# A change to a kernel

A Trainium2 kernel in Tile for eight cores. Each change is traced through the code before it is run; then its result is given, and at the end why.

## The inputs

From the reference program:

~~~python
D_MODEL = 1024
BATCH = 1
SEQ = 1024
DEPTH = 1
CHUNK = 64
N_META = 16
N_SB_HEADS = 8
SB_HEAD_DIM = 64
SB_WIDTH = N_SB_HEADS * SB_HEAD_DIM
CONV_CHANNELS = 512
CONV_KERNEL = 31
MIX_WIDTH = SB_WIDTH + CONV_CHANNELS
IN_COLS = 3 * SB_WIDTH + 2 * CONV_CHANNELS
D_FF = ((8 * D_MODEL // 3 + 255) // 256) * 256
QUERY_BLOCK = 128
EPS = 1e-6
kernel_name = "hybrid_stickbreak_conformer_conv_block"
_drawn_inputs = setup_float32
def setup_float32(seed: int = 0) -> dict:
    key = jax.random.key(0)
    ks = jax.random.split(key, 16)
    f32 = jnp.float32
    nrm = lambda k, shape, s: jax.random.normal(k, shape, f32) * s
    return {
        "x": jax.random.normal(ks[0], (BATCH, SEQ, D_MODEL), f32),
        "meta_tokens": nrm(ks[1], (N_META, D_MODEL), 1.0),
        "mix_norm_g": 1.0 + nrm(ks[2], (DEPTH, D_MODEL), 0.02),
        "w_in": nrm(ks[3], (DEPTH, D_MODEL, IN_COLS), D_MODEL ** -0.5),
        "conv_dw_w": nrm(ks[4], (DEPTH, CONV_KERNEL, CONV_CHANNELS), CONV_KERNEL ** -0.5),
        "conv_dw_b": nrm(ks[5], (DEPTH, CONV_CHANNELS), 0.02),
        "conv_ln_g": 1.0 + nrm(ks[6], (DEPTH, CONV_CHANNELS), 0.02),
        "conv_ln_b": nrm(ks[7], (DEPTH, CONV_CHANNELS), 0.02),
        "w_out": nrm(ks[8], (DEPTH, MIX_WIDTH, D_MODEL), MIX_WIDTH ** -0.5),
        "ffn_norm_g": 1.0 + nrm(ks[9], (DEPTH, D_MODEL), 0.02),
        "w_gate": nrm(ks[10], (DEPTH, D_MODEL, D_FF), D_MODEL ** -0.5),
        "w_up": nrm(ks[11], (DEPTH, D_MODEL, D_FF), D_MODEL ** -0.5),
        "w_down": nrm(ks[12], (DEPTH, D_FF, D_MODEL), D_FF ** -0.5),
        "final_norm_g": 1.0 + nrm(ks[13], (D_MODEL,), 0.02),
    }
def setup_float32(seed=0):
    import zlib
    import numpy as np
    out = dict(_drawn_inputs(seed))
    spreads = {}
    factors = {'mix_norm_g': 4.137,
     'conv_dw_b': 3.813,
     'conv_ln_g': 15.863,
     'conv_ln_b': 36.056,
     'ffn_norm_g': 4.37,
     'final_norm_g': 20.543}
    for name, (base, spread) in spreads.items():
        noise = np.random.default_rng([zlib.crc32(name.encode()), seed]).standard_normal(out[name].shape)
        drawn = base * np.exp(spread * noise) if base else spread * noise
        out[name] = __import__('jax').numpy.asarray(drawn.astype(out[name].dtype))
    for name, factor in factors.items():
        out[name] = (out[name] * factor).astype(out[name].dtype)
    return out
def setup_inputs():
    return {k: jnp.asarray(v).astype(jnp.bfloat16) for k, v in setup_float32(0).items()}
~~~

## The kernel

This version passes the check below.

~~~python
import concourse.bass as bass
import concourse.tile as tile
from concourse import mybir
from concourse.kernels.custom_comms.mesh import tile_mesh_alltoall_device
from concourse.libnrt import PhysicalAddress, get_dma_mask_from_physical
from concourse.replica_groups import logical_to_physical_core_id
BF = mybir.dt.bfloat16
F32 = mybir.dt.float32
AF = mybir.ActivationFunctionType
OP = mybir.AluOpType
GROUPS = [list(range(8))]
EPS = 1e-6
D = 1024
KT = 8
NT = 1040
FF = 2816
NEG = -1.0e30
def input_shard_spec():
    ax = ("core_a", "core_b", "hbm")
    return {
        "x": (None, ax, None),
        "conv_dw_w": (None, None, ax),
        "conv_dw_b": (None, ax),
    }
def kernel(tc, ins, outs):
    nc = tc.nc
    out = outs[0]
    x = ins["x"][0]
    meta = ins["meta_tokens"]
    SZ = 190 * 1024
    with tc.sbuf_pool(name="s", bufs=1) as sp, tc.psum_pool(name="ps", bufs=1) as psum:
        WG, WU, WD, WO = 0, 45056, 90112, 135168
        R2 = WO + 16384
        class Region:
            def __init__(self, base, end):
                self.at, self.end = base, end
            def size(self, shape, dt):
                n = 1
                for k in shape[1:]:
                    n *= k
                n *= 4 if dt == F32 else 2
                return -(-n // 32) * 32
            def tile(self, shape, dt, name):
                n = self.size(shape, dt)
                t = sp.tile(shape, dt, name=name, offset=self.at, bufs=1)
                self.at += n
                assert self.at <= self.end, (name, self.at)
                return t
            def later(self, shape, dt, name):
                at = self.at
                self.at += self.size(shape, dt)
                assert self.at <= self.end, (name, self.at)
                return lambda: sp.tile(shape, dt, name=name, offset=at, bufs=1)
            def ring(self, shape, dt, name, bufs):
                n = self.size(shape, dt)
                base = self.at
                self.at += n * bufs
                assert self.at <= self.end, (name, self.at)
                cnt = [0]
                def get():
                    i = cnt[0]
                    cnt[0] += 1
                    return sp.tile(shape, dt, name=f"{name}_{i}", offset=base + (i % bufs) * n)
                return get
        C = Region(R2, SZ)
        xown = C.tile([128, D], BF, "xown")
        ident = C.tile([128, 128], BF, "ident")
        ones = C.tile([128, 128], BF, "ones")
        mhalf = C.tile([128, 1], F32, "mhalf")
        scr = C.tile([128, 2], F32, "scr")
        gf = C.tile([128, 8], F32, "gf")
        lngf = C.tile([128, 4], F32, "lngf")
        lnbf = C.tile([128, 4], F32, "lnbf")
        glb = C.tile([128, D], BF, "glb")
        apk = C.tile([128, 4, 128], BF, "apk")
        cmx = C.tile([128, 4, 128], BF, "cmx")
        R3 = C.at
        B = Region(R3, SZ)
        A = Region(WD, WD + 45056)
        hm = [B.tile([128, 2, 128], BF, f"hm{i}") for i in range(4)]
        hall = [B.tile([128, 2, NT], BF, f"hall{i}") for i in range(4)]
        win = B.tile([128, KT, 5, 64], BF, "win")
        MT = B.at
        mt = B.tile([16, D], BF, "mt")
        mxs = B.tile([16, D], BF, "mxs")
        f32ring = B.ring([128, 512], F32, "f32", 4)
        print("proj end", B.at, SZ, flush=True)
        junk = sp.tile([128, D], BF, name="junk", offset=WD + 36000)
        xs = sp.tile([128, D], BF, name="xs", offset=WD + 38048)
        qT = A.tile([128, D], BF, "qT")
        kT = A.tile([128, NT], BF, "kT")
        tri = A.tile([128, 128], BF, "tri")
        hmeta = A.tile([128, KT, 16], BF, "hmeta")
        nones = A.tile([128, 128], BF, "nones")
        nident = A.tile([128, 128], BF, "nident")
        mask = A.tile([128, 128], BF, "mask")
        mask8 = A.tile([128, 16], BF, "mask8")
        vsb = A.tile([128, 9, 64], BF, "vsb")
        mgs = A.tile([128, 16], F32, "mgs")
        mtg = A.tile([64, 16], F32, "mtg")
        U = A.tile([128, 15 + NT // 2], BF, "U")
        sw = A.tile([128, 16, 2, 64], BF, "sw")
        i2 = A.tile([128, 64], BF, "i2")
        dw = A.tile([31, 2, 64], BF, "dw")
        gm = A.tile([128, KT], BF, "gm")
        gmr = A.tile([KT, 128], BF, "gmr")
        cr = A.tile([16, 128], BF, "cr")
        w2 = A.tile([128, 32], BF, "w2")
        dwb = A.tile([128, 1], BF, "dwb")
        dwbf = A.tile([128, 1], F32, "dwbf")
        sm = A.tile([128, 8], F32, "sm")
        sm2 = A.tile([128, 8], F32, "sm2")
        st6 = A.tile([128, 6], F32, "st6")
        mv = A.tile([128, 4], F32, "mv")
        apay = A.tile([128, 8, 64], BF, "apay")
        arecv = A.tile([128, 8, 64], BF, "arecv")
        cn = A.tile([128, 512], BF, "cn")
        make_SP = A.later([128, 5120], BF, "SP")
        make_LB = A.later([128, 4736 + 8 * 112], BF, "LB")
        make_C = A.later([128, 3680], BF, "C")
        print("att end", A.at, WD + 45056, flush=True)
        wo = sp.tile([128, KT, D], BF, name="wo", offset=WO)
        wg = sp.tile([128, KT, FF], BF, name="wg", offset=WG)
        wu = sp.tile([128, KT, FF], BF, name="wu", offset=WU)
        chunks = [(i * 512, min(512, FF - i * 512)) for i in range(6)]
        ET = mybir.EngineType
        region = tc.manual_schedule()
        region.__enter__()
        if True:
            uses = {}
            def bank(name, shape, dt, *banks):
                k = uses.get(banks, 0)
                uses[banks] = k + 1
                return psum.tile(shape, dt, name=f"{name}_{banks[0]}_{k}", offset=2048 * banks[k % len(banks)])
            qk = [bank("qk", [128, 512], F32, g) for g in range(2)]
            ccp = [bank("cc", [128, 512], F32, 2 + g) for g in range(2)]
            def rstd(dst, tmp, src, n):
                nc.gpsimd.tensor_scalar(tmp, src, EPS, None, op0=OP.add)
                nc.gpsimd.tensor_tensor(out=dst, in0=tmp, in1=mhalf[:n], op=OP.pow)
            wos = ins["w_out"][0].rearrange("(kt p) n -> p kt n", p=128)
            wgs = ins["w_gate"][0].rearrange("(kt p) n -> p kt n", p=128)
            wus = ins["w_up"][0].rearrange("(kt p) n -> p kt n", p=128)
            wlist = []
            for kt in (4, 5, 6, 7, 0, 1, 2, 3):
                wlist.append((wo[:, kt], wos[:, kt], wo[:, kt, 0:1]))
            for (o, n) in chunks:
                for dst, src in ((wg, wgs), (wu, wus)):
                    step = 4 if n < 512 else 1 if o < 1536 else 2
                    for k in range(0, KT, step):
                        wlist.append((dst[:, k : k + step, o : o + n], src[:, k : k + step, o : o + n], dst[:, k, o : o + 1]))
            wpos = [0]
            def weights(upto):
                for d, s, _ in wlist[wpos[0] : upto]:
                    nc.sync.dma_start(out=d, in_=s)
                wpos[0] = max(wpos[0], upto)
            def hold(src, copy):
                g = wlist[wpos[0]][2]
                copy(g[0 : src.shape[0]], src)
            with tc.collective(replica_groups=GROUPS, shared_outs=[h[:] for h in hall], sems=4) as cc:
                nc.sync.dma_start(out=xown[:], in_=x[:, :])
                nc.scalar.dma_start(out=mt[:], in_=meta[:, :])
                nc.scalar.dma_start(out=gmr[:], in_=ins["mix_norm_g"][0].rearrange("(kt p) -> kt p", p=128))
                pid = nc.sync.partition_id()
                win_src = ins["w_in"][0].rearrange("(kt p) (f e) -> p kt f e", p=128, f=5)
                def load_win(f):
                    nc.sync.dma_start(out=win[:, :, f], in_=win_src[:, :, f, bass.ds(pid * 64, 64)])
                for f in (0, 1, 3, 4):
                    load_win(f)
                nc.sync.dma_start(out=cr[0:4], in_=ins["conv_ln_g"][0].rearrange("(j p) -> j p", p=128))
                nc.sync.dma_start(out=cr[4:8], in_=ins["conv_ln_b"][0].rearrange("(j p) -> j p", p=128))
                nc.sync.dma_start(out=cr[8:16], in_=ins["ffn_norm_g"][0].rearrange("(kt p) -> kt p", p=128))
                nc.vector.memset(apay[:], 0.0)
                nc.vector.memset(scr[:], 0.0)
                nc.vector.memset(mhalf[:], -0.5)
                nc.vector.memset(ones[:], 1.0)
                nc.vector.memset(nones[:], -1.0)
                nc.vector.memset(mask[:], 0.0)
                nc.vector.memset(w2[:], 0.0)
                nc.vector.memset(U[:, 0:15], 0.0)
                nc.vector.memset(qT[64:128], 0.0)
                nc.vector.memset(kT[64:128], 0.0)
                nc.vector.memset(mask8[:], 0.0)
                nc.scalar.activation(scr[:, 1:2], scr[:, 0:1], AF.Tanh)
                nc.gpsimd.memset(ident[:], 1.0)
                nc.gpsimd.affine_select(ident[:], ident[:], pattern=[[1, 128]], compare_op=OP.is_equal, fill=0.0, base=0, channel_multiplier=-1)
                for k in range(2):
                    nc.gpsimd.dma_start(out=dw[:, k], in_=ins["conv_dw_w"][0])
                dwb_src = ins["conv_dw_b"][0].rearrange("(c o) -> c o", o=1)
                nc.gpsimd.dma_start(out=dwb[0:64], in_=dwb_src, allow_slow_non_contiguous=True)
                nc.scalar.activation(junk[:, 0:576], xown[:, 0:576], AF.Square, scale=1.0 / 32.0, accum_out=sm[:, 0:1])
                nc.vector.scalar_tensor_tensor(junk[:, 576:1024], in0=xown[:, 576:1024], scalar=1.0 / 1024.0, in1=xown[:, 576:1024], op0=OP.mult, op1=OP.mult, accum_out=sm[:, 3:4])
                nc.vector.scalar_tensor_tensor(sm[:, 1:2], in0=sm[:, 0:1], scalar=EPS, in1=sm[:, 3:4], op0=OP.add, op1=OP.add)
                nc.gpsimd.tensor_tensor(out=sm[:, 2:3], in0=sm[:, 1:2], in1=mhalf[:], op=OP.pow)
                nc.scalar.activation(mxs[:], mt[:], AF.Square, scale=1.0 / 32.0, accum_out=sm2[:16, 0:1])
                rstd(sm2[:16, 2:3], sm2[:16, 1:2], sm2[:16, 0:1], 16)
                warm = bank("warm", [128, 512], F32, 4)
                def warmup(n):
                    for _ in range(n):
                        nc.tensor.matmul(warm[:], lhsT=apay[:, 0:2].rearrange("p a b -> p (a b)"), rhs=apay[:].rearrange("p a b -> p (a b)"), start=True, stop=True)
                warmup(7)
                gmp = bank("gmp", [128, KT], BF, 5)
                nc.tensor.transpose(gmp[:], gmr[:], ident[0:KT, 0:KT])
                nc.vector.tensor_copy(gm[:], gmp[:])
                warmup(2)
                for q in range(4):
                    s = slice(q * 256, q * 256 + 256)
                    nc.vector.tensor_scalar(xs[:, s], xown[:, s], sm[:, 2:3], None, op0=OP.mult)
                for q in range(4):
                    hp = bank("hp", [128, 2, 128], BF, 6, 7)
                    for k in range(2):
                        kt = q * 2 + k
                        nc.tensor.transpose(hp[:, k], xs[:, kt * 128 : (kt + 1) * 128], ident[:])
                    nc.vector.tensor_tensor(out=hm[q][:], in0=hp[:], in1=gm[:, 2 * q : 2 * q + 2].unsqueeze(2).broadcast_to([128, 2, 128]), op=OP.mult)
                if True:
                    for q in range(4):
                        cc.remote_dma_broadcast_einops(hall[q][:, :, 16:NT], hm[q][:], remote_sem=cc.sems[q], repeat="R p k t -> S p k (R t)")
                    nc.vector.tensor_copy(win[:, 0, 2, 0:1], hm[3][:, 0, 0:1])
                    load_win(2)
                    nc.sync.dma_start(out=dwb[64:128], in_=dwb_src, allow_slow_non_contiguous=True)
                    weights(32)
                    warmup(6)
                    nc.scalar.mul(mxs[:], mt[:], sm2[:16, 2:3])
                    mp = bank("mp", [128, KT, 16], BF, 5)
                    for kt in range(KT):
                        nc.tensor.transpose(mp[:, kt], mxs[:, kt * 128 : (kt + 1) * 128], ident[:16, :16])
                    wt = bank("wt", [128, 32], BF, 4)
                    crp = bank("crp", [128, 16], BF, 7)
                    nc.tensor.transpose(crp[:], cr[:], ident[0:16, 0:16])
                    nc.tensor.transpose(wt[:, 0:31], dw[:].rearrange("j a c -> j (a c)"), ident[0:31, 0:31])
                    nc.vector.tensor_tensor(out=hmeta[:], in0=mp[:], in1=gm[:].unsqueeze(2).broadcast_to([128, KT, 16]), op=OP.mult)
                    nc.vector.tensor_scalar(lngf[:], crp[:, 0:4], 0.5, None, op0=OP.mult)
                    nc.vector.tensor_scalar(lnbf[:], crp[:, 4:8], 0.5, None, op0=OP.mult)
                    nc.vector.tensor_copy(gf[:], crp[:, 8:16])
                    nc.vector.tensor_copy(i2[0:64], ident[0:64, 0:64])
                    nc.vector.tensor_copy(i2[64:128], ident[64:128, 64:128])
                    nc.vector.tensor_scalar(w2[0:64, 1:32], wt[0:64, 0:31], 0.5, None, op0=OP.mult)
                    nc.vector.tensor_scalar(w2[64:128, 0:31], wt[64:128, 0:31], 0.5, None, op0=OP.mult)
                    nc.gpsimd.affine_select(mask[:], mask[:], pattern=[[1, 128]], compare_op=OP.is_gt, fill=NEG, base=0, channel_multiplier=-1)
                    nc.gpsimd.tensor_scalar(nident[:], ident[:], -1.0, None, op0=OP.mult)
                    nc.gpsimd.memset(tri[:], -1.0)
                    nc.gpsimd.affine_select(tri[:], tri[:], pattern=[[-1, 128]], compare_op=OP.is_gt, fill=0.0, base=0, channel_multiplier=1)
                    nc.gpsimd.affine_select(mask8[:], mask8[:], pattern=[[0, 16]], compare_op=OP.is_ge, fill=NEG, base=-112, channel_multiplier=1)
                    nc.gpsimd.affine_select(mask8[:], mask8[:], pattern=[[1, 16]], compare_op=OP.is_gt, fill=NEG, base=112, channel_multiplier=-1)
                    for p2 in range(2):
                        st = 1 - p2
                        w2v = w2[:].rearrange("p (d two) -> p d two", two=2)[:, :, st : st + 1]
                        nc.gpsimd.tensor_tensor(
                            out=sw[:, :, p2, :],
                            in0=i2[:].unsqueeze(1).broadcast_to([128, 16, 64]),
                            in1=w2v.broadcast_to([128, 16, 64]),
                            op=OP.mult,
                        )
                    for q in range(4):
                        cc.wait_inc(cc.sems[q], 16, acquire=[hall[q][:]])
            for q in range(4):
                nc.vector.tensor_copy(hall[q][:, :, 0:16], hmeta[:, 2 * q : 2 * q + 2])
            def hpos(kt, lo, n):
                return hall[kt // 2][:, kt % 2, lo : lo + n]
            def wcol(kt, f):
                return win[:, kt, f : f + 2].rearrange("p a b -> p (a b)")
            def mm(out_, kt, f, rhs):
                nc.tensor.matmul(out_, lhsT=wcol(kt, f), rhs=rhs, start=kt == 0, stop=kt == KT - 1)
            def gate(g, a, t, n, s0):
                nc.scalar.activation(t, g, AF.Tanh, scale=0.5)
                def mul():
                    for p in range(2):
                        nc.vector.scalar_tensor_tensor(
                            U[p * 64 : (p + 1) * 64, 15 + s0 : 15 + s0 + n // 2],
                            in0=t.rearrange("c (s two) -> c s two", two=2)[:, :, p],
                            scalar=1.0,
                            in1=a.rearrange("c (s two) -> c s two", two=2)[:, :, p],
                            op0=OP.add,
                            op1=OP.mult,
                        )
                return mul
            def project_conv(g, lo, hi):
                for kt in range(lo, hi):
                    mm(ccp[g][:], kt, 3, hpos(kt, 16 + 512 * g, 512))
            def project_qk(lo, hi):
                for g in (1, 0):
                    for kt in range(lo, hi):
                        mm(qk[g][:], kt, 0, hpos(kt, 16 + 512 * g, 512))
            mq = bank("mq", [128, 3, 64], F32, 5)
            for q in range(4):
                for g in range(2):
                    if q == 3:
                        project_conv(g, 2 * q, 2 * q + 2)
                project_qk(2 * q, 2 * q + 2)
                if q == 0:
                    for kt in range(KT):
                        mm(mq[:, 0, 0:16], kt, 0, hmeta[:, kt])
                    for kt in range(KT):
                        mm(mq[:, 2, 0:16], kt, 3, hmeta[:, kt])
                for g in range(2):
                    if q < 3:
                        project_conv(g, 2 * q, 2 * q + 2)
            nc.vector.tensor_copy(kT[0:64, 0:16], mq[64:128, 0, 0:16])
            nc.vector.tensor_copy(mgs[:], mq[:, 2, 0:16])
            mul_m = gate(mgs[64:128], mgs[0:64], mtg[:], 16, 0)
            t0_, t1_ = f32ring(), f32ring()
            mul_0 = gate(ccp[0][64:128], ccp[0][0:64], t0_[0:64], 512, 8)
            mul_1 = gate(ccp[1][64:128], ccp[1][0:64], t1_[0:64], 512, 264)
            mul_m()
            vp = bank("vp", [128, 8, 64], F32, 7)
            def project_v(r):
                d = vp[:, r] if r < 8 else vq[:]
                for kt in range(KT):
                    nc.tensor.matmul(d, lhsT=hpos(kt, min(128 * r, NT - 128), 128), rhs=win[:, kt, 2], start=kt == 0, stop=kt == KT - 1)
            nc.scalar.copy(qT[0:64, 512:1024], qk[1][0:64])
            nc.scalar.activation(scr[:, 1:2], scr[:, 0:1], AF.Softplus)
            nc.vector.tensor_copy(kT[0:64, 528:1040], qk[1][64:128])
            nc.vector.tensor_copy(kT[0:64, 16:528], qk[0][64:128])
            mul_0()
            mul_1()
            vq = bank("vq", [128, 64], F32, 3)
            nc.gpsimd.tensor_copy(dwbf[:], dwb[:])
            cpay = sp.tile([64, 8, 128], BF, name="cpay", offset=MT)
            crecv = sp.tile([64, 8, 128], BF, name="crecv", offset=MT + 2048)
            SP, LB, CC = make_SP(), make_LB(), make_C()
            groups = [[(1, 8), (1, 7), (1, 6)], [(1, 5)], [(1, 4)], [(1, 3)], [(1, 2)], [(1, 1)], [(1, 0)], [(0, 4), (0, 3), (0, 2)], [(0, 1)], [(0, 0)]]
            def first(h, m):
                return max(128 * m - 16, 512 * h)
            where = {}
            at = 0
            for b, members in enumerate(groups):
                o = 0
                for h, m in members:
                    n = 512 * h + 512 - first(h, m)
                    pad = 112 if first(h, m) == 128 * m - 16 else 0
                    if pad:
                        nc.gpsimd.memset(LB[:, at : at + pad], 0.0)
                    where[h, m] = (b, o, n, at + pad)
                    o += n
                    at += pad + n
            def piece(m):
                b, o, n, _ = where[m]
                return SP[:, b * 512 + o : b * 512 + o + n]
            def lb(m):
                _, _, n, at = where[m]
                return LB[:, at : at + n]
            later = {}
            at = 0
            for h in (1, 0):
                top = 4 * h + 4
                later[h, top] = piece((h, top))
                for m in range(top - 1, 0, -1):
                    n = where[h, m][2]
                    later[h, m] = CC[:, at : at + n]
                    at += n
            on_act = (3, 4, 5, 6)
            def scores(b):
                z = bank("z", [128, 512], F32, 4, 5, 6)
                ops = []
                for h, m in groups[b]:
                    _, o, n, _ = where[h, m]
                    f = first(h, m)
                    k0 = min(128 * m, NT - 128)
                    ops.append((z[:, o : o + n], kT[:, k0 : k0 + 128], qT[:, f : f + n]))
                    skip = f - (128 * m - 16)
                    if skip < 128:
                        e = min(128 - skip, n)
                        ops.append((z[:, o : o + e], ident[:], mask8[:] if m == 8 else mask[:, skip : skip + e]))
                for k, (d, l, r) in enumerate(ops):
                    nc.tensor.matmul(d, lhsT=l, rhs=r, start=k == 0, stop=k == len(ops) - 1)
                w = sum(where[m][2] for m in groups[b])
                if b in on_act:
                    (m,) = groups[b]
                    nc.scalar.activation(piece(m), z[:], AF.Softplus, scale=0.125)
                    nc.scalar.activation(lb(m), z[:], AF.Softplus, scale=-0.125)
                    return
                s32 = f32ring()
                nc.scalar.activation(s32[:, :w], z[:, :w], AF.Softplus, scale=0.125)
                if b == 0:
                    nc.scalar.copy(qT[0:64, 0:512], qk[0][0:64])
                nc.gpsimd.tensor_copy(SP[:, 512 * b : 512 * b + w], s32[:, :w])
                for m in groups[b]:
                    _, o, n, _ = where[m]
                    nc.vector.scalar_tensor_tensor(lb(m), in0=z[:, o : o + n], scalar=0.125, in1=s32[:, o : o + n], op0=OP.mult, op1=OP.subtract)
                for h, m in groups[b]:
                    _, o, n, _ = where[h, m]
                    if (h, m + 1) in where and m and n > where[h, m + 1][2]:
                        e = n - where[h, m + 1][2]
                        nc.gpsimd.tensor_copy(later[h, m][:, :e], s32[:, o : o + e])
            def add_later(h, m):
                n, n1 = where[h, m][2], where[h, m + 1][2]
                nc.vector.tensor_tensor(out=later[h, m][:, n - n1 : n], in0=piece((h, m))[:, n - n1 : n], in1=later[h, m + 1], op=OP.add)
            on_dve = (4, 5, 6)
            def weigh(b):
                p = bank("p", [128, 512], F32, 0, 1, 5, 6, 4)
                ops = []
                for h, m in groups[b]:
                    _, o, n, _ = where[h, m]
                    d = p[:, o : o + n]
                    ops.append((d, tri[:], piece((h, m))))
                    if b not in on_dve:
                        ops.append((d, nident[:] if b in on_act else ident[:], lb((h, m))))
                    if (h, m + 1) in later:
                        n1 = where[h, m + 1][2]
                        ops.append((p[:, o + n - n1 : o + n], nones[:], later[h, m + 1]))
                for k, (d, l, r) in enumerate(ops):
                    nc.tensor.matmul(d, lhsT=l, rhs=r, start=k == 0, stop=k == len(ops) - 1)
                if b in on_dve:
                    (m,) = groups[b]
                    t = f32ring()
                    nc.vector.tensor_tensor(out=t[:], in0=p[:], in1=lb(m), op=OP.subtract if b in on_act else OP.add)
                    nc.scalar.activation(lb(m), t[:], AF.Exp)
                    return
                for m in groups[b]:
                    _, o, n, _ = where[m]
                    nc.scalar.activation(lb(m), p[:, o : o + n], AF.Exp)
            def values(av, i):
                h = i // 4
                for m in range(i + 2):
                    c = where[h, m][3] - first(h, m) + 128 * i
                    nc.tensor.matmul(av, lhsT=LB[:, c : c + 128], rhs=vsb[:, m], start=m == 0, stop=m == i + 1)
            def conv(cv, lo, hi):
                for d in range(lo, hi):
                    nc.tensor.matmul(cv[:], lhsT=sw[:, d].rearrange("p a b -> p (a b)"), rhs=U[:, d + 8 : d + 8 + 512], start=d == 0, stop=d == 15)
            def conv_send(cv):
                for p in range(2):
                    nc.scalar.activation(
                        cpay[:].rearrange("c r (s two) -> c (r s) two", two=2)[:, :, p],
                        cv[p * 64 : (p + 1) * 64],
                        AF.Identity,
                        bias=dwbf[p * 64 : (p + 1) * 64],
                    )
                weights(50)
                tile_mesh_alltoall_device(tc, crecv[:], cpay[:], replica_groups=GROUPS)
            def conv_norm():
                ct = bank("ct", [128, 512], BF, 3)
                for c in range(8):
                    nc.tensor.transpose(ct[:, c * 64 : (c + 1) * 64], crecv[:, c], ident[0:64, 0:64])
                nc.vector.bn_stats(st6[:], ct[:])
                nc.vector.bn_aggr(mv[:, 0:2], st6[:])
                rstd(mv[:, 3:4], mv[:, 2:3], mv[:, 1:2], 128)
                return ct
            def conv_affine(ct):
                nc.vector.scalar_tensor_tensor(mv[:, 2:3], in0=mv[:, 0:1], scalar=-1.0, in1=mv[:, 3:4], op0=OP.mult, op1=OP.mult)
                nc.vector.tensor_scalar(cn[:], ct[:], mv[:, 3:4], mv[:, 2:3], op0=OP.mult, op1=OP.add)
            def conv_back():
                ctb = bank("ctb", [128, 4, 128], BF, 2)
                for j in range(4):
                    nc.tensor.transpose(ctb[:, j], cn[:, j * 128 : (j + 1) * 128], ident[:])
                return ctb
            def conv_silu(ctb):
                y, th = f32ring(), f32ring()
                for j in range(4):
                    nc.vector.tensor_scalar(y[:, j * 128 : (j + 1) * 128], ctb[:, j], lngf[:, j : j + 1], lnbf[:, j : j + 1], op0=OP.mult, op1=OP.add)
                nc.scalar.activation(th[:], y[:], AF.Tanh)
                def last():
                    nc.vector.scalar_tensor_tensor(cmx[:].rearrange("p a b -> p (a b)"), in0=th[:], scalar=1.0, in1=y[:], op0=OP.add, op1=OP.mult)
                return last
            def out_residual(m):
                nc.tensor.matmul(ho[m // 4][:, m % 4], lhsT=xown[:, m * 128 : (m + 1) * 128], rhs=ident[:], start=m % 4 == 0, stop=False)
            def out_conv(m):
                hm = ho[m // 4][:, m % 4]
                cs = slice(m * 128, (m + 1) * 128)
                for j in range(4):
                    nc.tensor.matmul(hm, lhsT=wo[:, 4 + j, cs], rhs=cmx[:, j], start=False, stop=False)
            cv = bank("cv", [128, 512], F32, 2)
            cv = bank("cv", [128, 512], F32, 2)
            fills = [lambda r=r: project_v(r) for r in range(5)]
            fills += [lambda d=d: conv(cv, d, d + 1) for d in range(16)]
            fills += [lambda r=r: project_v(r) for r in range(5, 9)]
            def fill(n):
                for _ in range(n):
                    if fills:
                        fills.pop(0)()
            adds = {0: [(1, 7), (1, 6)], 1: [(1, 5)], 2: [(1, 4)], 3: [(1, 3)], 4: [(1, 2)], 5: [(1, 1)], 7: [(0, 3), (0, 2)], 8: [(0, 1)]}
            fill(4)
            prev = None
            for b, n in ((0, 1), (1, 0), (2, 3), (3, 4), (4, 4), (5, 5), (6, 1), (7, 1), (8, 1), (9, 1)):
                scores(b)
                for h, j in adds.get(prev, ()):
                    add_later(h, j)
                prev = b
                fill(n)
                if b == 7:
                    conv_send(cv)
            nc.scalar.activation(scr[:, 1:2], scr[:, 0:1], AF.Exp)
            nc.vector.tensor_copy(vsb[:, 0:8], vp[:])
            nc.vector.tensor_copy(vsb[:, 8], vq[:])
            for b in (0, 1, 2, 3, 4):
                weigh(b)
            ct = conv_norm()
            weigh(5)
            conv_affine(ct)
            for b in (6, 7):
                weigh(b)
            ctb = conv_back()
            weigh(8)
            silu_last = conv_silu(ctb)
            silu_last()
            weigh(9)
            nc.scalar.activation(scr[:, 1:2], scr[:, 0:1], AF.Silu)
            for h, pb in ((1, 7), (0, 3)):
                av = bank("av", [128, 4, 64], F32, pb)
                for i in range(4 * h + 3, 4 * h - 1, -1):
                    values(av[:, i - 4 * h], i)
                nc.vector.tensor_copy(apay[:, 4 * h : 4 * h + 4], av[:])
            hold(apay[:, 0, 0:1], nc.vector.tensor_copy)
            tile_mesh_alltoall_device(tc, arecv[:], apay[:], replica_groups=GROUPS)
            ho = [bank("ho", [128, 4, 128], F32, 5 + i) for i in range(2)]
            for m in range(8):
                out_residual(m)
            for m in range(4):
                out_conv(m)
            ap = bank("ap", [128, 4, 128], BF, 0)
            for j in range(4):
                nc.tensor.transpose(ap[:, j], arecv[:, 2 * j : 2 * j + 2].rearrange("p a b -> p (a b)"), ident[:])
            nc.vector.tensor_copy(apk[:], ap[:])
            for m in range(4, 8):
                out_conv(m)
            weights(len(wlist))
            F = Region(R3, SZ)
            hT = F.tile([128, 8, 128], BF, "hT")
            hTr = F.tile([128, 8, 128], BF, "hTr")
            sq = F.tile([128, 8, 128], BF, "sq")
            aT = F.tile([128, 22, 128], BF, "aT")
            oL = F.tile([128, 512], BF, "oL")
            oR = F.tile([128, 512], BF, "oR")
            t0 = F.tile([128, 768], F32, "t0")
            junk2 = F.tile([128, 512], BF, "junk2")
            ms = F.tile([128, 4], F32, "ms")
            ms3 = F.tile([128, 6], F32, "ms3")
            rs = F.tile([128, 128], F32, "rs")
            re = F.tile([128, 128], F32, "re")
            idf = F.tile([128, 128], F32, "idf")
            gr = F.ring([128, 4, 128], F32, "gs", 2)
            slr = F.ring([128, 4, 128], F32, "sl", 2)
            ur = F.ring([128, 4, 128], F32, "us", 2)
            for m in range(8):
                hm = ho[m // 4][:, m % 4]
                for j in range(4):
                    nc.tensor.matmul(hm, lhsT=wo[:, j, m * 128 : (m + 1) * 128], rhs=apk[:, j], start=False, stop=j == 3 and m % 4 == 3)
                if m % 4 == 3:
                    nc.vector.tensor_tensor(out=hT[:, m - 3 : m + 1], in0=ho[m // 4][:], in1=gf[:, m - 3 : m + 1].unsqueeze(2).broadcast_to([128, 4, 128]), op=OP.mult)
                    nc.scalar.activation(sq[:, m - 3 : m + 1], ho[m // 4][:], AF.Square, scale=1.0 / 32.0)
                    nc.scalar.copy(hTr[:, m - 3 : m + 1], ho[m // 4][:])
        if True:
            wd = sp.tile([128, 22, D], BF, name="wd", offset=WD)
            wds = ins["w_down"][0].rearrange("(f p) n -> p f n", p=128)
            nc.sync.dma_start(out=glb[:], in_=ins["final_norm_g"].rearrange("(o n) -> o n", o=1).broadcast_to([128, D]))
            quarters = [(0, 512, 2), (512, 256, 4), (768, 256, 4)]
            for o, n, step in quarters:
                for f in range(0, 22, step):
                    e = min(22, f + step)
                    nc.sync.dma_start(out=wd[:, f:e, o : o + n], in_=wds[:, f:e, o : o + n])
            def up(ci):
                o, n = chunks[ci]
                nf = n // 128
                g = bank("g", [128, 4, 128], F32, 2, 3)
                u = bank("u", [128, 4, 128], F32, 0, 1)
                for kt in range(KT):
                    for f in range(nf):
                        nc.tensor.matmul(g[:, f], lhsT=wg[:, kt, o + f * 128 : o + f * 128 + 128], rhs=hT[:, kt], start=kt == 0 and f == 0, stop=kt == KT - 1 and f == nf - 1)
                if ci == 0:
                    ss = bank("ss", [128, 2, 128], F32, 4)
                    for m in range(8):
                        nc.tensor.matmul(ss[:, 0, 0:1], lhsT=sq[:, m], rhs=ones[:, 0:1], start=m == 0, stop=m == 7)
                    nc.vector.tensor_scalar(ms[:, 2:3], ss[:, 0, 0:1], EPS, None, op0=OP.add)
                    nc.gpsimd.tensor_tensor(out=ms[:, 3:4], in0=ms[:, 2:3], in1=mhalf[:], op=OP.pow)
                    nc.vector.tensor_copy(re[:], ms[:, 3:4].broadcast_to([128, 128]))
                    nc.vector.tensor_copy(idf[:], ident[:])
                for kt in range(KT):
                    for f in range(nf):
                        nc.tensor.matmul(u[:, f], lhsT=wu[:, kt, o + f * 128 : o + f * 128 + 128], rhs=hT[:, kt], start=kt == 0 and f == 0, stop=kt == KT - 1 and f == nf - 1)
                if ci == 0:
                    nc.tensor.matmul(ss[:, 1], lhsT=re[:], rhs=idf[:], start=True, stop=True)
                    nc.vector.tensor_copy(rs[:], ss[:, 1])
                gs, sl, us = gr(), slr(), ur()
                rb = rs[:].unsqueeze(1).broadcast_to([128, nf, 128])
                nc.vector.tensor_tensor(out=gs[:, :nf], in0=g[:, :nf], in1=rb, op=OP.mult)
                nc.scalar.activation(sl[:, :nf], gs[:, :nf], AF.Silu)
                nc.vector.tensor_tensor(out=us[:, :nf], in0=u[:, :nf], in1=rb, op=OP.mult)
                nc.vector.tensor_tensor(out=aT[:, ci * 4 : ci * 4 + nf], in0=us[:, :nf], in1=sl[:, :nf], op=OP.mult)
            for ci in range(6):
                up(ci)
            root = nc.partition_id(engines=[ET.SP, ET.Activation])
            dn = [bank("dn", [128, n], F32, 5 + i) for i, (_, n, _) in enumerate(quarters)]
            nc.scalar.activation(scr[:, 1:2], mhalf[:], AF.Abs_reciprocal_sqrt)
            for i, (o, n, _) in enumerate(quarters):
                for m in range(n // 128):
                    nc.tensor.matmul(dn[i][:, m * 128 : (m + 1) * 128], lhsT=hTr[:, o // 128 + m], rhs=ident[:], start=m == 0, stop=False)
                for f in range(22):
                    nc.tensor.matmul(dn[i][:], lhsT=aT[:, f], rhs=wd[:, f, o : o + n], start=False, stop=f == 21)
                nc.scalar.activation(junk2[:, :n], dn[i][:], AF.Square, scale=1.0 / 32.0, accum_out=ms3[:, i : i + 1])
                if i < 2:
                    nc.vector.tensor_tensor(out=t0[:, o : o + n], in0=dn[i][:], in1=glb[:, o : o + n], op=OP.mult)
                if i == 1:
                    nc.vector.scalar_tensor_tensor(ms3[:, 3:4], in0=ms3[:, 0:1], scalar=EPS, in1=ms3[:, 1:2], op0=OP.add, op1=OP.add)
            nc.scalar.activation(ms3[:, 4:5], ms3[:, 2:3], AF.Abs_reciprocal_sqrt, bias=ms3[:, 3:4])
            nc.vector.tensor_scalar(oL[:], t0[:, 0:512], ms3[:, 4:5], None, op0=OP.mult)
            nc.scalar.mul(oR[:, 0:256], t0[:, 512:768], ms3[:, 4:5])
            nc.vector.scalar_tensor_tensor(oR[:, 256:512], in0=dn[2][:], scalar=ms3[:, 4:5], in1=glb[:, 768:1024], op0=OP.mult, op1=OP.mult)
            nc.sync.dma_start(out=out[0, 0:128, 0:512], in_=oL[:])
            nc.scalar.dma_start(out=out[0, 0:128, 512:1024], in_=oR[:])
            parts = [oL, oR]
            every = [sp.tile([128, 7, 512], BF, name=f"every{i}", offset=WO + 7168 * i) for i in range(2)]
            with tc.collective(replica_groups=GROUPS, shared_outs=[e[:] for e in every], sems=14) as cc:
                for arm in tc.SwitchCoreId([mybir.EngineType.Pool], n=128):
                    rank = arm.logical % 8
                    first = arm.logical - rank
                    to = logical_to_physical_core_id(first, arm.node_id_4)
                    if rank:
                        pa = PhysicalAddress.from_phys(to, node_id=arm.node_id_4)
                        for i in range(2):
                            cc.remote_dma(
                                every[i][:, rank - 1],
                                parts[i][:],
                                remote_sem=cc.sems[i * 7 + rank - 1],
                                pid=pa.pnc,
                                routing_id=pa.rid,
                                dma_engine_mask=get_dma_mask_from_physical(int(arm) % 128, to),
                            )
                    else:
                        cc.wait_entry_barrier(synchronizes=[e[:] for e in every])
                        for i in range(2):
                            for r in range(1, 8):
                                src = logical_to_physical_core_id(first + r, arm.node_id_4)
                                n = bin(get_dma_mask_from_physical(src, to)).count("1")
                                cc.wait_inc(cc.sems[i * 7 + r - 1], n, acquire=[every[i][:, r - 1]])
            with tc.If(root == 0):
                for i in range(2):
                    for r in range(1, 8):
                        eng = nc.sync if r % 2 else nc.scalar
                        eng.dma_start(out=out[0, r * 128 : (r + 1) * 128, i * 512 : (i + 1) * 512], in_=every[i][:, r - 1])
            region.__exit__(None, None, None)
~~~

## The check

Each version is built for the chip and then run in the instruction-level simulator with its race detector on. The run must end, and the outputs must be finite and agree with the reference within bounds. A version can fail by a data race, a semaphore race, a deadlock, NaN or inf, wrong values, a read of memory that it has not written, or a refusal by the build. The simulator fills memory that was never written with NaN and refuses most reads of bytes that still belong to an earlier tile. Tile gives a tile its slot at its first write; tiles of one tag take their slots in the order in which the code first writes them, while other ready work may be reordered; a deadlock over slots is found when the kernel is built.

## Change 1, to the kernel above

~~~diff
--- before.py
+++ after.py
@@ -347,7 +347,7 @@
                     n = where[h, m][2]
                     later[h, m] = CC[:, at : at + n]
                     at += n
-            on_act = (3, 4, 5, 6)
+            on_act = (3, 4)
             def scores(b):
                 z = bank("z", [128, 512], F32, 4, 5, 6)
                 ops = []
@@ -469,29 +469,26 @@
             adds = {0: [(1, 7), (1, 6)], 1: [(1, 5)], 2: [(1, 4)], 3: [(1, 3)], 4: [(1, 2)], 5: [(1, 1)], 7: [(0, 3), (0, 2)], 8: [(0, 1)]}
             fill(4)
             prev = None
-            for b, n in ((0, 1), (1, 0), (2, 3), (3, 4), (4, 4), (5, 5), (6, 1), (7, 1), (8, 1), (9, 1)):
+            for b, n in ((0, 1), (1, 0), (2, 1), (3, 3), (4, 3), (5, 2), (6, 2), (7, 2), (8, 2), (9, 5)):
                 scores(b)
                 for h, j in adds.get(prev, ()):
                     add_later(h, j)
                 prev = b
                 fill(n)
-                if b == 7:
-                    conv_send(cv)
             nc.scalar.activation(scr[:, 1:2], scr[:, 0:1], AF.Exp)
+            conv_send(cv)
+            for b in (0, 1, 2, 3, 4, 5):
+                weigh(b)
+            nc.vector.tensor_copy(vsb[:, 8], vq[:])
+            ct = conv_norm()
+            weigh(6)
             nc.vector.tensor_copy(vsb[:, 0:8], vp[:])
-            nc.vector.tensor_copy(vsb[:, 8], vq[:])
-            for b in (0, 1, 2, 3, 4):
-                weigh(b)
-            ct = conv_norm()
-            weigh(5)
             conv_affine(ct)
-            for b in (6, 7):
-                weigh(b)
+            weigh(7)
+            weigh(8)
             ctb = conv_back()
-            weigh(8)
+            weigh(9)
             silu_last = conv_silu(ctb)
-            silu_last()
-            weigh(9)
             nc.scalar.activation(scr[:, 1:2], scr[:, 0:1], AF.Silu)
             for h, pb in ((1, 7), (0, 3)):
                 av = bank("av", [128, 4, 64], F32, pb)
@@ -500,6 +497,7 @@
                 nc.vector.tensor_copy(apay[:, 4 * h : 4 * h + 4], av[:])
             hold(apay[:, 0, 0:1], nc.vector.tensor_copy)
             tile_mesh_alltoall_device(tc, arecv[:], apay[:], replica_groups=GROUPS)
+            silu_last()
             ho = [bank("ho", [128, 4, 128], F32, 5 + i) for i in range(2)]
             for m in range(8):
                 out_residual(m)
~~~

### Trace

1. The hunks in order.
   - `on_act` shrinks from `(3, 4, 5, 6)` to `(3, 4)`. This touches `scores(5)`, `scores(6)`, `weigh(5)`, `weigh(6)`, the ring `f32`, `SP`, `LB` and z banks 4, 5, 6.
   - The fill counts per block change. This touches `vp` (bank 7), `vq` (bank 3) and `cv` (bank 2).
   - `conv_send(cv)` moves from after block 7 to after the loop. This touches `cpay`, `crecv`, `weights(50)` and the first all-to-all.
   - The `vsb` copies, `conv_norm`, `conv_affine`, `conv_back` and `conv_silu` move among the `weigh` calls. This touches banks 2, 3, 7 and `mv`, `cn`.
   - `silu_last()` moves behind the second all-to-all. This touches `y`, `th` and `cmx`.

2. Does the sign of `lb` stay consistent for blocks 5 and 6? Before, `scores` wrote `Softplus(-0.125 z)`, which is positive, and `weigh` used `OP.subtract`. Now blocks 5 and 6 reach `in0=z, scalar=0.125, in1=s32, op0=OP.mult, op1=OP.subtract`, giving 0.125z − softplus(0.125z) = −softplus(−0.125z). Both blocks are in `on_dve = (4, 5, 6)`, where `op=OP.subtract if b in on_act else OP.add` now selects add. The value is the same. Block 4 stays in both sets and still subtracts; block 3 still uses `nident`; blocks 7 to 9 use `ident`.

3. Do the new operands obey the engine rules? `scalar_tensor_tensor` reads one PSUM tensor, `z`, and one SBUF tensor, `s32`. The Trainium skill page on PSUM allows a VectorE instruction one tensor input from PSUM, so this is legal. `nc.gpsimd.tensor_copy(SP[...], s32[...])` stays in SBUF, which GpSimd can reach. ScalarE reads z first, and VectorE needs ScalarE's `s32`, so the two reads of one bank cannot overlap.

4. Are all bytes of `later` still written? Its head is copied only if `n > where[h, m + 1][2]`. For (1, 1), `first` = max(112, 512) = 512 and n = 512; (1, 2) also has 512, so no copy is wanted. For (1, 0) the condition `and m` is false. The block that needs a head in the single groups is (1, 4): 512 against 400 for (1, 5), so e = 112, in block 2, which was never in `on_act`. `add_later(1, 1)` runs after `scores(6)` and reads `piece((1, 1))`, now written by GpSimd earlier in program order. Tile tracks that dependency.

5. The ring `f32` has four slots. `t0_` takes 0 and `t1_` takes 1. Then `s32` of blocks 0, 1, 2, 5, 6, 7, 8, 9 takes 2, 3, 0, 1, 2, 3, 0, 1. The `t` tiles of `weigh(4)`, `weigh(5)`, `weigh(6)` take 2, 3, 0, then `y` takes 1 and `th` takes 2. Is any tile read after its successor is written? Slot 1: `t1_` is last read by `mul_1()` before `scores(0)`; block 5's `s32` is finished inside `scores(5)`; block 9's is finished before the weighing. Slot 2: block 6's `s32` ends in `scores(6)`, and `t` of `weigh(4)` ends with its Exp before `th`. Slots 0 and 3 end the same way: `t0_` is last read by `mul_0()` before `scores(0)`, the others inside the function that made the tile. After `th` there is no ring call, so the late `silu_last` still reads live tiles.

6. The fills are 5 + 16 + 4 = 25. The calls total 4 + (1+0+1+3+3+2+2+2+2+5) = 25. The cumulative count is 5 after block 0, 5 after block 1, 6 after block 2, 12 after block 4, 20 after block 8 and 25 after block 9. The convolution occupies indices 5 to 20, so its last step is the first of the five fills at block 9. Would `conv_send` inside the loop have been early? It would have been, at 18 after block 7, but the call now follows the loop, when index 20 has been issued. `cv` therefore has all sixteen terms. The four remaining fills write `vp` rows 5 to 7 and `vq`.

7. Is an accumulation group broken by other starts in its bank? `cv` has bank 2 to itself while its sixteen matmuls are spread over the loop. z rotates over 4, 5, 6; `vp` is in 7 and `vq` in 3. Each `project_v(r)` finishes its eight matmuls in one call, so a later `start` in bank 7 clears only bits of finished columns. The page on PSUM says the bits, not the data, are cleared.

8. Banks after the loop. `weigh` uses 0, 1, 5, 6, 4 and then again 0, 1, 5, 6, 4 for blocks 0 to 9. The reused bank's `p` was consumed five calls earlier. `vq` in bank 3 is copied by `nc.vector.tensor_copy(vsb[:, 8], vq[:])` before `conv_norm` writes `ct` there. `vp` in bank 7 is copied after `weigh(6)`, before `av` takes bank 7. `ct` stays in bank 3 until `conv_affine`, and nothing else takes that bank meanwhile. `ctb` takes bank 2 after `conv_send` has read `cv`. Every `vsb` column is written before `values`.

9. Can the new queue order form a cycle? TensorE runs `weigh(0)` to `weigh(5)`, the `ct` transposes, `weigh(6)`, `weigh(7)`, `weigh(8)`, the `ctb` transposes, `weigh(9)`. The `ct` transposes wait for `crecv`, which depends on `cpay`, written by ScalarE before any of the Exp work. VectorE runs the `weigh(4)` and `weigh(5)` sums, the `vq` copy, `bn_stats`, the `weigh(6)` sum, the `vp` copy and the affine. GpSimd's `rstd` needs only `bn_aggr`. `weigh(9)` in bank 4 needs only the `weigh(4)` sum. ScalarE meets `Tanh` after `weigh(9)`, and its input `y` depends on `ctb`, which precedes `weigh(9)` on TensorE. Every edge points backward in the written order.

10. The all-to-all's interior is not printed, so its semaphores are not judged. From the printed lines each core still calls the two exchanges in the same order, and `conv_norm` consumes `crecv` before the second call. `cpay` keeps its offset `MT`, over `mt` and `mxs`, whose reads ended in the prologue. GpSimd has no `SP` copy left behind the first exchange.

11. `weights(50)` now comes later, but `hold` still follows it, so `wlist[50]` is marked as before. Items 32 to 49 land in `wg` and `wu`, bytes 0 to 90112, below `A` at 90112. Nothing between uses those bytes.

12. `silu_last` writes `cmx` before `out_conv(0)` reads it. `y` and `th` overlap region `F`, whose first writes come after that call in the code, so they wait on its reads. Does the late call depend on `arecv`? It reads only `th` and `y`, and `ap` is transposed after the conv products.

13. Weighing: the riskiest new accesses are the two extra `s32` tiles, which shift every later ring slot, and the sign of `lb` for blocks 5 and 6. The first closes because each tile's last reader precedes the next call for its slot; the second closes at `OP.subtract if b in on_act else OP.add`. The counts, banks and queue order also close. The remaining doubt is the unprinted exchange. The forecast is a pass.

Verdict before the run: it passes the check (chance of passing: 89 in 100).

### Result

The version passed the check.

## Why change 1 passed

A near version deadlocked:

~~~text
concourse.bass_interp.DeadlockException: Deadlock detected!
Tile ct_3_2_652 (needed by I-653, InstMatmult from kernel.py::432) is waiting for a slot of tag 'offset=6144 bytes=2048 bufs=1 align_bytes=32' of pool 'ps' (bufs=1); all of that tag's slots are held by vq_3_1_389.
If the tiles on a line above must be live at the same time, raise bufs= for their tag or give some of them another tag.
If tiles on the same bytes must be live at the same time, give one of them other bytes, for example with offset= or a larger ring window.
Core 0, ins I-654, InstMatmult from kernel.py::432 deadlocked waiting for instruction I-653, InstMatmult from kernel.py::432 to start in instruction I-654
[cut]
~~~

From that version to this one:

~~~diff
--- before.py
+++ after.py
@@ -480,8 +480,8 @@
             for b in (0, 1, 2, 3, 4, 5):
                 weigh(b)
+            nc.vector.tensor_copy(vsb[:, 8], vq[:])
             ct = conv_norm()
             weigh(6)
             nc.vector.tensor_copy(vsb[:, 0:8], vp[:])
-            nc.vector.tensor_copy(vsb[:, 8], vq[:])
             conv_affine(ct)
             weigh(7)
~~~

The riskiest place is PSUM bank 3, offset 3 × 2048 = 6144. After `ccp[1]`, two tiles follow each other there before the second `av`: `vq = bank("vq", [128, 64], F32, 3)` and `ct = bank("ct", [128, 512], BF, 3)`. `ct` can take the slot only when the last reader of `vq` is done. That reader is `nc.vector.tensor_copy(vsb[:, 8], vq[:])`. In this version it stands before `ct = conv_norm()`. It reads only what the last `project_v` wrote, and nothing ahead of it on VectorE needs `ct`, so it can free the bank for the transposes into `ct`.

In the near version the copy stood after `conv_norm` and `weigh(6)`. The transposes needed the slot. On VectorE, `nc.vector.bn_stats(st6[:], ct[:])` stood before the copy and needed the transposes. The copy that would free the slot therefore waited behind an instruction that waited for the slot. The message names the slot half of this, and the VectorE half is read from the code: `ct_3_2_652`, needed by I-653, waits for the slot of tag `offset=6144 ...`, "held by vq_3_1_389". The rule comes from the message and the stated slot rule. I-654 waiting for I-653 is the queue behind it.

The copy of `vp` may stay late, because bank 7 is next taken by `av`. In the kernel before the change both copies stood ahead of every `weigh`.

On a chip. No chip run of this version is shown, and a pass in the simulator leaves that open.

The trace in hindsight. The forecast was right. Step 8 decided it, with the `vq` copy before `conv_norm` writes `ct`; step 9 put the copy before `bn_stats` on VectorE.

Step 4, "The block that needs a head in the single groups is (1, 4)": (1, 5) and (0, 1) need one too, 128 columns each, in blocks 1 and 8.
Step 9, "before any of the Exp work": the `scr` Exp precedes `conv_send`.
Step 10, `cpay` "over `mt` and `mxs`": it covers 2048 bytes, `mt` only; `crecv` covers `mxs`.
Step 12, "`y` and `th` overlap region `F`": `F` ends at R3 + 31808, `th` starts at R3 + 32000. "`ap` is transposed after the conv products": only after four of eight.

The pass settles step 10's doubt about the unprinted exchange for the simulator only.

To carry over. When a PSUM tile's last read is moved later, find the next tile written to the same bank and check that this read stands, on its engine's queue, ahead of every instruction that needs the new tile.
